# A change to a kernel

A Trainium2 kernel in raw Bass. Each change is traced through the code before it is run; then its result is given, and at the end why.

## The inputs

From the reference program:

~~~python
D_MODEL = 1024
BATCH = 1
SEQ = 512
DEPTH = 2
CHUNK = 64
N_META = 16
BLOCK_Q = 128
EPS = 1e-6
SB_HEADS = 8
SB_HEAD_DIM = D_MODEL // 16
SB_WIDTH = SB_HEADS * SB_HEAD_DIM
CONV_CH = D_MODEL // 2
CONV_K = 3
IN_COLS = 3 * SB_WIDTH + 3 * CONV_CH
POOL_WINDOWS = (2, 4, 8, 16)
POOL_CH = D_MODEL // len(POOL_WINDOWS)
PEER_HEADS = 8
PEER_NKEYS = 128
PEER_N = PEER_NKEYS * PEER_NKEYS
PEER_TOPK = 16
PEER_HALF = 128
PEER_TOKEN_BLOCK = 128
N_EVEN = (DEPTH + 1) // 2
N_ODD = DEPTH // 2
kernel_name = 'hybrid_stickbreak_conv_pool_peer_encoder'
_drawn_inputs = setup_inputs
def setup_inputs(seed: int = 0) -> dict:
    key = jax.random.key(seed)
    ks = jax.random.split(key, 16)
    f32 = jnp.float32
    nrm = lambda k, shape, scale: jax.random.normal(k, shape, f32) * scale
    gain = lambda k, shape: 1.0 + 0.02 * jax.random.normal(k, shape, f32)
    return {
        'x': nrm(ks[0], (BATCH, SEQ, D_MODEL), 1.0),
        'meta_tokens': nrm(ks[1], (N_META, D_MODEL), 1.0),
        'even_norm_g': gain(ks[2], (N_EVEN, D_MODEL)),
        'even_w_in': nrm(ks[3], (N_EVEN, D_MODEL, IN_COLS), D_MODEL ** -0.5),
        'even_q_norm_g': gain(ks[4], (N_EVEN, SB_HEAD_DIM)),
        'even_k_norm_g': gain(ks[5], (N_EVEN, SB_HEAD_DIM)),
        'even_conv_w': nrm(ks[6], (N_EVEN, CONV_K, CONV_CH), CONV_K ** -0.5),
        'even_w_out': nrm(ks[7], (N_EVEN, SB_WIDTH + CONV_CH, D_MODEL), (SB_WIDTH + CONV_CH) ** -0.5),
        'odd_norm_g': gain(ks[8], (N_ODD, D_MODEL)),
        'odd_pool_w': nrm(ks[9], (N_ODD, len(POOL_WINDOWS), POOL_CH, POOL_CH), POOL_CH ** -0.5),
        'odd_pool_scale': gain(ks[10], (N_ODD, D_MODEL)),
        'ffn_norm_g': gain(ks[11], (DEPTH, D_MODEL)),
        'peer_w_query': nrm(ks[12], (DEPTH, D_MODEL, PEER_HEADS * 2 * PEER_HALF), D_MODEL ** -0.5),
        'peer_sub_keys': nrm(ks[13], (DEPTH, 2, PEER_HEADS, PEER_NKEYS, PEER_HALF), PEER_HALF ** -0.5),
        'peer_u': nrm(ks[14], (DEPTH, PEER_N, D_MODEL), D_MODEL ** -0.5),
        'peer_v': nrm(ks[15], (DEPTH, PEER_N, D_MODEL), PEER_HEADS ** -0.5),
    }
def setup_inputs(seed=0):
    import zlib
    import numpy as np
    out = dict(_drawn_inputs(seed))
    spreads = {}
    factors = {'even_q_norm_g': 4.287,
     'even_k_norm_g': 3.897,
     'odd_norm_g': 10.816,
     'odd_pool_scale': 10.066,
     'ffn_norm_g': 2.998}
    for name, (base, spread) in spreads.items():
        noise = np.random.default_rng([zlib.crc32(name.encode()), seed]).standard_normal(out[name].shape)
        drawn = base * np.exp(spread * noise) if base else spread * noise
        out[name] = __import__('jax').numpy.asarray(drawn.astype(out[name].dtype))
    for name, factor in factors.items():
        out[name] = (out[name] * factor).astype(out[name].dtype)
    return out
~~~

## The kernel

This version passes the check below. Parts that the changes do not touch are left out, as marked.

~~~python
import numpy as np
import concourse.bass as bass
from concourse import mybir
from contextlib import ExitStack
F32 = mybir.dt.float32
BF16 = mybir.dt.bfloat16
U32 = mybir.dt.uint32
ALU = mybir.AluOpType
ACT = mybir.ActivationFunctionType
AX = mybir.AxisListType
P = 128
D = 1024
KD = D // P
META = 16
SEQ = 512
XT = SEQ // P
TILES = XT + 1
HEADS = 8
DH = 64
# ... lines 20 to 25 left out
CHUNK = 16
TILE_CHUNKS = P // CHUNK
PAIRS = TILE_CHUNKS // 2
CHUNKS = 1 + 2 * XT * TILE_CHUNKS
# ... lines 30 to 32 left out
LISTS = 4
# ... lines 34 to 46 left out
def wait(eng, sem, value):
    if not (isinstance(value, int) and value <= 0):
# ... lines 49 to 51 left out
def first_piece(job):
    return 0 if isinstance(job, int) and job == 0 else PAIRS * job - (PAIRS - 1)
def rows_of(tile):
    return META if tile == XT else P
def cols_of(tile):
    return slice(SEQ, SEQ + META) if tile == XT else slice(P * tile, P * tile + P)
def program(nc, x, meta_tokens, even_norm_g, even_w_in, even_q_norm_g, even_k_norm_g, even_conv_w,
# ... lines 59 to 62 left out
    with ctx:
        def sem(name):
            return ctx.enter_context(nc.semaphore(name))
        def sb(name, shape, dt=F32, where=ctx):
            return where.enter_context(nc.sbuf_tensor(name, shape, dt))
        hres = sb("hres", [P, TILES, D])
        ident = sb("ident", [P, P])
        eps_col = sb("eps_col", [P, 1])
        ss = sb("ss", [P, TILES])
        rstd = sb("rstd", [P, TILES])
        nt_a = sb("newton_a", [P, 80])
        nt_b = sb("newton_b", [P, 80])
        psum = ctx.enter_context(nc.psum_tensor("psum", [P, 8, 512], F32))
        with mixer:
            def sbm(name, shape, dt=F32):
                return sb(name, shape, dt, mixer)
            hT = sbm("hT", [P, KD, SEQ + META])
# ... lines 80 to 83 left out
            qkv = sbm("qkv", [P, TILES, 3, GROUP])
            w_ring = sbm("w_ring", [P, 2, KD, GROUP])
            catT = sbm("catT", [P, KD, SEQ + META])
            qs = [sbm(f"qs{i}", [P, TILES, DH]) for i in range(2)]
            ks = [sbm(f"ks{i}", [P, TILES, DH]) for i in range(2)]
            vs = [sbm(f"vs{i}", [P, TILES, DH]) for i in range(2)]
# ... lines 90 to 93 left out
            ssqk = sbm("ssqk", [P, TILES, 16])
            rqk = sbm("rqk", [P, TILES, 16])
            even_g = sbm("even_g", [P, KD])
# ... lines 97 to 106 left out
            w_out_sb = w_ring[:, :, :, :].rearrange("p a k n -> p (a k n)").rearrange("p (k n) -> p k n", k=KD)
        wq = sb("wq", [P, KD, 2 * D])
# ... lines 109 to 118 left out
        hbT = sb("hbT", [P, KD, P])
# ... lines 120 to 128 left out
        cand = sb("cand", [P, 512])
# ... lines 130 to 140 left out
        top_i = sb("top_i", [P, P])
        soft = sb("soft", [P, P])
        soft_sum = sb("soft_sum", [P, HEADS])
        soft_r = sb("soft_r", [P, HEADS])
        idxT = sb("idxT", [P, CHUNKS * CHUNK], U32)
        gateT = sb("gateT", [P, CHUNKS * CHUNK])
        idx_u = [sb(f"idx_u{i}", [P, CHUNK], U32) for i in range(2)]
        idx_v = [sb(f"idx_v{i}", [P, CHUNK], U32) for i in range(2)]
# ... lines 149 to 155 stand in the diff
        zeros = sb("zeros", [P, 512], BF16)
        parts_dram = nc.dram_tensor("parts_dram", [CHUNKS, PARTS, CHUNK, D], BF16, kind="Internal").ap()
        bc = [psum[:, 0:2, :], psum[:, 2:4, :]]
        y_ps = psum[:, 4:6, :]
        FA, FB = psum[:, 6, :], psum[:, 7, :]
        s_x = [sem(f"x_loaded{t}") for t in range(TILES)]
        s_small = sem("small_loaded")
        s_win = [sem(f"w_in_loaded{i}") for i in range(2)]
# ... lines 164 to 194 left out
        s_proj = sem("out_projected")
        s_mix = sem("mixer_added")
# ... lines 197 to 217 left out
        s_topk = sem("topk_step")
        s_routed = sem("two_heads_routed")
# ... lines 220 to 223 left out
        s_gateT = sem("gates_transposed")
        s_idx = sem("tile_routed")
# ... lines 226 to 250 left out
        Z_AT = {3: (0, 0), 2: (0, P), 1: (1, 0), 0: (2, 0), XT: (3, 0)}
        Z_META = (1, 384)
        SEGMENTS = [(slice(0, 1), 0, 384), (slice(1, 2), 0, 400), (slice(2, 4), 0, 512)]
        def z_cols(t, b):
            bank, at = Z_AT[b]
            return t[:, bank, at:at + (512 if b == XT else SEQ - P * b)]
# ... lines 257 to 262 left out
        def newton(dve, steps, guess, total, n, result, last):
            w = guess.shape[-1]
            a, b = nt_a[0:guess.shape[0], 0:w], nt_b[0:guess.shape[0], 0:w]
            steps.did(nc.vector.tensor_scalar(a, total, 1.0 / n, EPS, ALU.mult, ALU.add))
# ... lines 267 to 272 left out
            nc.vector.tensor_tensor(result, guess, b, ALU.mult).then_inc(last, 1)
        META_ROWS = hres[0:META, XT, :]
        def mixer_sync(sp_):
            for t in range(XT):
                sp_.dma_start(hres[:, t, :], x[0, P * t:P * t + P, :]).then_inc(s_x[t], 16)
            sp_.dma_start(hres[0:META, XT, :], meta_tokens[:, :]).then_inc(s_x[XT], 16)
            w_in = even_w_in[0].rearrange("(k p) n -> p k n", p=P)
            for g in range(6):
                if g >= 2:
                    if g - 2 < 3:
                        sp_.wait_ge(s_qkv_ps, TILES * (g - 1))
# ... lines 284 to 296 left out
            sp_.dma_start(w_out_sb, even_w_out[0].rearrange("(k p) n -> p k n", p=P)).then_inc(s_wout, 16)
        SMALL = 6 * 16
        def wq_sync(sp_, layer, k0, k1):
            if layer == 0:
                if k0 == 0:
                    sp_.wait_ge(s_fm_ps, 12)
                    sp_.wait_ge(s_conv, 8)
                    sp_.wait_ge(s_ssqk, TILES)
# ... lines 305 to 307 left out
            elif k0 == 0:
                sp_.wait_ge(s_q_ps, first_piece(5))
# ... lines 310 to 314 left out
        def keys_sync(sp_, layer, half):
            if half == 0:
# ... lines 317 to 319 left out
                else:
                    sp_.wait_ge(s_q_ps, first_piece(5))
# ... lines 322 to 329 left out
        def odd_weights_sync(sp_):
            sp_.wait_ge(s_proj, 2 * TILES)
# ... lines 332 to 336 left out
        def save_parts(sp_, job, chunk, n_tokens):
            sp_.wait_ge(s_parts, job + 1)
            n = n_tokens // CHUNK
            for i in range(PARTS):
                sp_.dma_start(parts_dram[bass.ds(chunk, n), i, :, :], part[i][0:n_tokens, :]).then_inc(s_saved, 16)
            sp_.wait_ge(s_saved, 16 * PARTS * (job + 1))
            apart(sp_)
        def fetch_parts(sp_, u, par):
            wait(sp_, s_dot, CHUNK * (u - 1))
            sp_.dma_start(hparts[:, par, :], parts_dram[bass.ds(u, 1), :, :, :].rearrange("u a t d -> (u a t) d")).then_inc(s_fetched[par], 16)
# ... lines 347 to 411 left out
        def mixer_tensor(pe):
            pe.wait_ge(s_const, MIXER_CONSTANTS)
            for i, t in enumerate(range(TILES)):
                n = rows_of(t)
# ... lines 416 to 418 left out
                for k in range(KD):
                    last = nc.tensor.transpose(psum[:, 2 * (i % 2) + k // 4, n * (k % 4):n * (k % 4) + n],
                                               xn[0:n, i % 2, P * k:P * k + P], ident[0:n, 0:n])
                last.then_inc(s_xnT, 1)
            pe.wait_ge(s_hT, 2 * TILES)
            for g in range(3):
                pe.wait_ge(s_win[g % 2], 16 * (g // 2 + 1))
                for t in range(TILES):
                    i = TILES * g + t
                    if i >= 4:
                        pe.wait_ge(s_qkv, i - 3)
                    n = rows_of(t)
                    for k in range(KD):
                        last = nc.tensor.matmul(psum[0:n, 4 + i % 4, :], hT[:, k, cols_of(t)], w_ring[:, g % 2, k, :],
                                                start=(k == 0), stop=(k == KD - 1))
                    last.then_inc(s_qkv_ps, 1)
            pe.wait_ge(s_qkv, 3 * TILES)
            for g in range(3):
                pe.wait_ge(s_win[(g + 3) % 2], 16 * ((g + 3) // 2 + 1))
                for m in range(4):
# ... lines 439 to 444 left out
                    for k in range(KD):
                        w = w_ring[:, (g + 3) % 2, k, P * m:P * m + P]
                        nc.tensor.matmul(psum[:, 4 + 2 * (i % 2), :], w, hT[:, k, 0:SEQ], start=(k == 0), stop=(k == KD - 1))
                        last = nc.tensor.matmul(psum[:, 5 + 2 * (i % 2), 0:META], w, hT[:, k, SEQ:SEQ + META],
                                                start=(k == 0), stop=(k == KD - 1))
                    last.then_inc(s_fm_ps, 1)
            pe.wait_ge(s_fm_u, 8)
            def transpose_qk(h, par):
# ... lines 453 to 455 left out
                for i, src in enumerate((qs[par], ks[par])):
                    for t in range(TILES):
                        n = rows_of(t)
                        bank = 4 * par + 2 * i + t // XT
                        at = P * (t % XT)
                        last = nc.tensor.transpose(psum[0:DH, bank, at:at + n], src[0:n, t, :], ident[0:n, 0:n])
                last.then_inc(s_qkT_ps, 1)
            def scores(h, par):
                pe.wait_ge(s_qkT, 4 * h + 4)
                for b in KEY_BLOCKS + [XT]:
                    bank, at = Z_AT[b]
                    q0 = 0 if b == XT else P * b
                    nc.tensor.matmul(psum[:, 4 * par + bank, at:at + SEQ - q0], kT[par][:, P * b:P * b + P],
                                     qT[par][:, q0:SEQ], start=(at == 0), stop=True, skip_group_check=True)
                nc.tensor.matmul(psum[:, 4 * par + Z_META[0], Z_META[1]:Z_META[1] + META], kT[par][:, SEQ:SEQ + P],
                                 qT[par][:, SEQ:SEQ + META], start=False, stop=True,
                                 skip_group_check=True).then_inc(s_z, 1)
            def add(bank, cols, lhsT, rhs):
                return nc.tensor.matmul(psum[:, bank, cols], lhsT, rhs, start=False, stop=True, skip_group_check=True)
            def subtract_later(h, par, segment):
                pe.wait_ge(s_sp, 3 * h + segment + 1)
                for b in ((3, 2), (1,), (0,))[segment]:
                    bank, at = Z_AT[b]
                    bank += 4 * par
                    end = at + SEQ - P * b
                    add(bank, slice(at, end), neg_tri[:, :], z_cols(sp[par], b))
                    if b + 1 < XT:
                        add(bank, slice(at + P, end), neg_rest[:, :], z_cols(sp[par], b + 1))
                    last = add(bank, slice(at, at + P), ident_b[:, :], neg[:, :])
                if segment == 1:
                    bank, cols = 4 * par + Z_META[0], slice(Z_META[1], Z_META[1] + META)
                    add(bank, cols, neg_tri[0:META, :], sp[par][0:META, Z_META[0], cols])
                    last = add(bank, cols, ident_b[:, :], neg[:, 0:META])
                if segment == 2:
                    add(4 * par + 3, slice(0, SEQ), neg_tri[0:META, :], sp[par][0:META, 3, :])
                    last = add(4 * par + 3, slice(0, SEQ), neg_ones[:, :], z_cols(sp[par], 0))
                last.then_inc(s_S, 1)
            def attend(h, par):
                pe.wait_ge(s_v_in, h + 1)
                for segment, blocks in enumerate(((3, 2), (1,), (0, XT))):
                    pe.wait_ge(s_w, 3 * h + segment + 1)
                    for b in blocks:
                        q0, rows = (0, META) if b == XT else (P * b, P)
                        last = nc.tensor.matmul(psum[0:DH, 4 * par, q0:SEQ], vs[par][0:rows, b, :],
                                                z_cols(wts, b)[0:rows, :], start=(b == 3), stop=True, skip_group_check=True)
                nc.tensor.matmul(psum[0:DH, 4 * par + 1, 0:META], vs[par][0:META, XT, :],
                                 wts[0:META, Z_META[0], Z_META[1]:Z_META[1] + META], start=True, stop=True).then_inc(s_av, 1)
            def head(h, par, more=True):
                if more:
# ... lines 505 to 507 left out
                if more:
# ... lines 509 to 511 left out
            transpose_qk(0, 0)
            scores(0, 0)
            with pe.Fori(0, HEADS // 2 - 1) as pair:
                head(2 * pair, 0)
                head(2 * pair + 1, 1)
            head(HEADS - 2, 0)
            head(HEADS - 1, 1, more=False)
            pe.wait_ge(s_att, 2 * HEADS)
# ... lines 520 to 542 stand in the diff
            a = Steps(act, s_act)
            for t in range(TILES):
                n = rows_of(t)
                act.wait_ge(s_x[t], 16)
                a.did(nc.scalar.activation(sp[t % 2][0:n, 0:2, :].rearrange("p a b -> p (a b)"),
                                           hres[0:n, t, :], ACT.Square, accum_out=ss[0:n, t:t + 1]))
                a.settle()
            a.did(nc.scalar.activation(rstd[:, :], ss[:, :], ACT.Ln, scale=1.0 / D, bias=eps_col[:, :]))
            a.settle()
            nc.scalar.activation(rstd[:, :], rstd[:, :], ACT.Exp, scale=-0.5).then_inc(s_ss, 1)
            for g in range(3):
                for t in range(TILES):
                    i = TILES * g + t
                    n = rows_of(t)
                    act.wait_ge(s_qkv_ps, i + 1)
                    nc.scalar.copy(qkv[0:n, t, g, :], psum[0:n, 4 + i % 4, :]).then_inc(s_qkv, 1)
            for i in range(8):
                act.wait_ge(s_fm_ps, i + 1)
                dst = gate_b[:, i, :] if i < 4 else conv_in[:, i - 4, 2:2 + META + SEQ]
                nc.scalar.copy(dst[:, META:META + SEQ], psum[:, 4 + 2 * (i % 2), :]).then_inc(s_fm_a, 1)
                nc.scalar.copy(dst[:, 0:META], psum[:, 5 + 2 * (i % 2), 0:META]).then_inc(s_fm_a, 1)
            act.wait_ge(s_ssqk, TILES)
# ... lines 565 to 567 left out
            def take_v(h, par):
                if not (isinstance(h, int) and h < 2):
                    act.wait_ge(s_av, h - 1)
                nc.scalar.copy(vs[par][:, :, :], qkv[:, :, 2, bass.ts(h, DH)]).then_inc(s_v_in, 1)
            def copy_qk(h, par):
                act.wait_ge(s_qkT_ps, h + 1)
                for i, (dst, gain) in enumerate(((qT[par], qg8), (kT[par], kg))):
                    bank = 4 * par + 2 * i
                    nc.scalar.activation(dst[:, 0:SEQ], psum[0:DH, bank, :], ACT.Copy, scale=gain[:, 0:1]).then_inc(s_qkT, 1)
                    nc.scalar.activation(dst[:, SEQ:SEQ + META], psum[0:DH, bank + 1, 0:META], ACT.Copy,
# ... lines 578 to 580 left out
            def log_terms(h, par, first, end):
                if first == 0:
                    act.wait_ge(s_z, h + 1)
                for func, segment, after in LOG_STEPS[first:end]:
                    banks, c0, c1 = SEGMENTS[segment]
                    dst = sp[par][:, banks, c0:c1]
                    src = dst
                    if func == ACT.Abs:
                        src = psum[:, banks.start + 4 * par:banks.stop + 4 * par, c0:c1]
                    else:
                        act.wait_ge(s_log, 9 * h + after)
                    nc.scalar.activation(dst, src, func, scale=-1.0 if func == ACT.Exp else 1.0,
                                         bias=1.0 if func == ACT.Ln else 0.0).then_inc(s_log, 1)
            def weights(h, par, segment):
                act.wait_ge(s_S, 3 * h + segment + 1)
                banks, c0, c1 = SEGMENTS[segment]
                nc.scalar.activation(wts[:, banks, c0:c1], psum[:, banks.start + 4 * par:banks.stop + 4 * par, c0:c1],
                                     ACT.Exp).then_inc(s_w, 1)
            def copy_out(h, par, block):
                act.wait_ge(s_av, h + 1)
                rows = slice(DH * par, DH * par + DH)
                nc.scalar.copy(catT[rows, block, 0:SEQ], psum[0:DH, 4 * par, :]).then_inc(s_att, 1)
                nc.scalar.copy(catT[rows, block, SEQ:SEQ + META], psum[0:DH, 4 * par + 1, 0:META]).then_inc(s_att, 1)
            def head(h, par, block, more=True, take=True):
                if more:
# ... lines 606 to 608 left out
                if more:
                    log_terms(h + 1, 1 - par, 0, 6)
                weights(h, par, 2)
                if more:
# ... lines 613 to 616 left out
                if more:
# ... lines 618 to 622 left out
            with act.Fori(0, HEADS // 2 - 1) as pair:
# ... lines 624 to 626 left out
            head(HEADS - 1, 1, HEADS // 2 - 1, more=False, take=False)
        def mixer_vector(dve):
# ... lines 629 to 634 left out
            for t in range(TILES):
                n = rows_of(t)
# ... lines 637 to 639 left out
                nc.vector.tensor_scalar(xn[0:n, t % 2, :], hres[0:n, t, :], rstd[0:n, t:t + 1], None, ALU.mult).then_inc(s_xn, 1)
                dve.wait_ge(s_xnT, t + 1)
                for half in range(2):
                    nc.vector.tensor_tensor(hT[:, 4 * half:4 * half + 4, cols_of(t)],
                                            psum[:, 2 * (t % 2) + half, 0:4 * n].rearrange("p (k n) -> p k n", k=4),
# ... lines 645 to 647 left out
            dve.wait_ge(s_xnT, TILES)
            for t in range(TILES):
                n = rows_of(t)
                dve.wait_ge(s_qkv, TILES + t + 1)
# ... lines 652 to 656 left out
                nc.vector.tensor_reduce(ssqk[0:n, t, :], xn[0:n, t % 2, :].rearrange("p (h c) -> p h c", c=DH), AX.X,
                                        ALU.add).then_inc(s_ssqk, 1)
# ... lines 659 to 661 left out
            for m in range(4):
# ... lines 663 to 665 left out
                for c0, c1, src in ((META, META + SEQ, psum[:, 4 + 2 * (m % 2), :]), (0, META, psum[:, 5 + 2 * (m % 2), 0:META])):
# ... lines 667 to 673 left out
                for i in (1, 2):
                    d.did(nc.vector.scalar_tensor_tensor(out=conv_y[:, :], in0=cin[:, i:i + n], scalar=conv_w[:, i, m:m + 1],
                                                         in1=conv_y[:, :], op0=ALU.mult, op1=ALU.add))
                    d.settle()
                nc.vector.tensor_tensor(catT[:, 4 + m, 0:SEQ], conv_y[:, META:n], gate_b[:, m, META:n], ALU.mult).then_inc(s_conv, 1)
                nc.vector.tensor_tensor(catT[:, 4 + m, SEQ:SEQ + META], conv_y[:, 0:META], gate_b[:, m, 0:META],
# ... lines 680 to 683 left out
            def scale_qk(h, par):
                if not (isinstance(h, int) and h < 2):
                    dve.wait_ge(s_qkT_ps, h - 1)
                for i, dst in enumerate((qs[par], ks[par])):
                    scale = rqk[:, :, bass.ds(h + HEADS * i, 1)].to_broadcast([P, TILES, DH])
                    nc.vector.tensor_tensor(dst[:, :, :], qkv[:, :, i, bass.ts(h, DH)], scale, ALU.mult).then_inc(s_qk_in, 1)
            def softplus(h, par):
                s = Steps(dve, s_dve, before + HEAD_STEPS * h)
                for segment, logs in enumerate((6, 8, 9)):
                    banks, c0, c1 = SEGMENTS[segment]
                    dve.wait_ge(s_log, 9 * h + logs)
                    s.did(nc.vector.scalar_tensor_tensor(out=sp[par][:, banks, c0:c1],
                                                         in0=psum[:, banks.start + 4 * par:banks.stop + 4 * par, c0:c1], scalar=0.0,
                                                         in1=sp[par][:, banks, c0:c1], op0=ALU.max, op1=ALU.add))
# ... lines 698 to 711 left out
                    v = z_cols(sp[par], b)[:, P:]
                    nc.vector.tensor_tensor(v, v, z_cols(sp[par], b + 1), ALU.add).then_inc(s_sp, 1)
                assert s.n == HEAD_STEPS
            scale_qk(0, 0)
            scale_qk(1, 1)
            with dve.Fori(0, HEADS // 2 - 1) as pair:
                for hh in range(2):
                    softplus(2 * pair + hh, hh)
# ... lines 720 to 726 stand in the diff
            if layer and not half:
                pe.wait_ge(s_routed, first_piece(5) + 1)
                pe.wait_ge(s_idx, 5)
            for i in range(8):
                last = nc.tensor.transpose((FA, FB)[i // 4][:, P * (i % 4):P * (i % 4) + P],
                                           raw_keys(layer, half)[:, i, :], ident[:, :])
            last.then_inc(s_keys_ps, 1)
        def keys_scalar(act, layer, half):
            lists = keysT[:, :, :].rearrange("c (h a) k -> c a h k", a=2)
            act.wait_ge(s_keys_ps, 2 * layer + half + 1)
            for p_ in range(2):
                nc.scalar.copy(lists[:, p_, 4 * half:4 * half + 4, :],
# ... lines 739 to 748 left out
        def transposed_scalar(act, job, n):
            act.wait_ge(s_hbT_ps, job + 1)
            for half in range(2):
                nc.scalar.copy(hbT[:, 4 * half:4 * half + 4, 0:n],
                               (FA, FB)[half][:, 0:4 * n].rearrange("p (k n) -> p k n", k=4)).then_inc(s_hbT, 1)
        def norm_vector(dve, job, n, src, layer):
            dve.wait_ge(s_hguess, job + 1)
            newton(dve, Steps(dve, s_hnewton, (NEWTON + 1) * job), rstd[0:n, 0:1], ss[0:n, 0:1], D, rstd[0:n, 0:1], s_hnewton)
            dve.wait_ge(s_hnewton, (NEWTON + 1) * (job + 1))
            dve.wait_ge(s_ffng, 16 * (layer + 1))
            dve.wait_ge(s_keys_ps, 2)
            nc.vector.scalar_tensor_tensor(out=hb[0:n, :], in0=src, scalar=rstd[0:n, 0:1], in1=ffn_g[0:n, :],
                                           op0=ALU.mult, op1=ALU.mult).then_inc(s_hb, 1)
            dve.wait_ge(s_hb, job + 1)
        def split_vector(dve, job, n, step):
            if step == 1:
                dve.wait_ge(s_hbT_ps, job + 1)
            if step:
                dve.wait_ge(s_split, SPLIT * job + step)
            if step % 2 == 0:
                nc.vector.tensor_copy(part[step // 2][0:n, :], hb[0:n, :]).then_inc(s_split if step < SPLIT else s_parts, 1)
            else:
                nc.vector.tensor_tensor(hb[0:n, :], hb[0:n, :], part[step // 2][0:n, :], ALU.subtract).then_inc(s_split, 1)
        def start_tensor(pe, job, n, layer):
# ... lines 773 to 780 stand in the diff
            for k in range(KD):
                last = nc.tensor.transpose((FA, FB)[k // 4][:, n * (k % 4):n * (k % 4) + n], hb[0:n, P * k:P * k + P],
                                           ident[0:n, 0:n])
            last.then_inc(s_hbT_ps, 1)
        def query_tensor(pe, piece, s, n, k0, k1, dst):
            for k in range(k0, k1):
                ins = nc.tensor.matmul(dst[0:n, :], hbT[:, k, 0:n], wq[:, k, bass.ts(s, 512)],
                                       start=(k == 0), stop=(k == KD - 1))
            if k1 == KD:
                ins.then_inc(s_q_ps, 1)
        def query_scalar(act, piece, n, src):
            act.wait_ge(s_q_ps, piece + 1)
            nc.scalar.copy(q_sb[0:n, :], src[0:n, :]).then_inc(s_q, 1)
        def queryT_tensor(pe, piece, n):
            pe.wait_ge(s_q, piece)
            apart(pe)
            for i in range(LISTS):
                last = nc.tensor.transpose(FB[:, n * i:n * i + n], q_sb[0:n, P * i:P * i + P], ident[0:n, 0:n])
            last.then_inc(s_qT_ps, 1)
        def queryT_scalar(act, piece, n):
            act.wait_ge(s_qT_ps, piece)
            nc.scalar.copy(q_T[:, :, 0:n], FB[:, 0:LISTS * n].rearrange("p (a n) -> p a n", a=LISTS)).then_inc(s_qT, 1)
        GROUPS = HEADS // 2
        META_BANKS = [psum[:, 4 + g, :] for g in range(GROUPS)]
        META_Q = [gateT[0:META, 0:512], gateT[0:META, 512:1024], q_sb[0:META, :], work[0:META, :]]
        metaT = q_T[:, :, :].rearrange("p a n -> p (a n)")[:, 0:LISTS * GROUPS * META]
        def meta_queries_tensor(pe):
            pe.wait_ge(s_hbT, 2)
            for g in range(GROUPS):
                for k in range(KD):
                    last = nc.tensor.matmul(META_BANKS[g][0:META, :], hbT[:, k, 0:META], wq[:, k, 512 * g:512 * g + 512],
                                            start=(k == 0), stop=(k == KD - 1))
                last.then_inc(s_meta_q_ps, 1)
            for g in range(GROUPS):
                pe.wait_ge(s_meta_q, g + 1)
                for i in range(LISTS):
                    at = META * (LISTS * g + i)
                    last = nc.tensor.transpose(QUERY_BANK[:, at:at + META], META_Q[g][:, P * i:P * i + P], ident[0:META, 0:META])
            last.then_inc(s_q_ps, 1)
        def meta_scores_tensor(pe):
            pe.wait_ge(s_qT, 1)
            for i in range(LISTS * GROUPS):
                at = P * (i % LISTS)
                last = nc.tensor.matmul(META_BANKS[i // LISTS][0:META, at:at + P], metaT[:, META * i:META * i + META],
                                        keysT[:, i, :], start=True, stop=True)
            last.then_inc(s_sc, 1)
        def meta_scalar(act):
            for g in range(GROUPS):
                act.wait_ge(s_meta_q_ps, g + 1)
                nc.scalar.copy(META_Q[g], META_BANKS[g][0:META, :]).then_inc(s_meta_q, 1)
            act.wait_ge(s_q_ps, 1)
            nc.scalar.copy(metaT, QUERY_BANK[:, 0:LISTS * GROUPS * META]).then_inc(s_qT, 1)
            act.wait_ge(s_cleared, 1)
            act.wait_ge(s_sc, 1)
            for g in range(GROUPS):
                nc.scalar.copy(cand[32 * g:32 * g + META, :], META_BANKS[g][0:META, :]).then_inc(s_spread, 1)
        def meta_tail_tensor(pe):
            pe.wait_ge(s_gate, 1)
            w = 2 * TOPK
            nc.tensor.transpose(META_BANKS[1][0:w, 0:P], soft[:, 0:w], ident[:, :])
            nc.tensor.transpose(META_BANKS[1][0:w, P:2 * P], top_i[:, 0:w], ident[:, :]).then_inc(s_gateT, 1)
        def meta_tables_scalar(act):
# ... lines 843 to 854 stand in the diff
                lists = keysT[:, bass.ds(LISTS * s + i, 1), :].rearrange("p a k -> p (a k)")
                last = nc.tensor.matmul(FA[0:n, P * i:P * i + P], q_T[:, i, 0:n], lists, start=True, stop=True)
            last.then_inc(s_sc, 1)
        s_read = sem("key_scores_read")
        s_meta_q_ps = sem("meta_queries_multiplied")
        s_meta_q = sem("meta_queries_copied")
        s_cleared = sem("meta_rows_cleared")
        s_spread = sem("meta_rows_spread")
        s_routed_in = sem("key_numbers_as_floats")
        s_onehot = sem("onehot_step")
        def topk_stages(dve, piece, s, n, meta=False):
            c = Steps(dve, s_topk, TOPK_STEPS * piece)
            e = Steps(dve, s_onehot, 8 * piece)
            r = slice(0, n)
            lists = [(cand if meta else FA)[r, P * i:P * i + P] for i in range(LISTS)]
            works = [work[r, P * i:P * i + P] for i in range(LISTS)]
            cands = [cand[r, 256 * h:256 * h + 256] for h in range(2)]
            cworks = [work[r, 256 * h:256 * h + 256] for h in range(2)]
            cand4 = cand[r, :].rearrange("p (h a b) -> p h a b", h=2, a=TOPK)
# ... lines 874 to 879 left out
            def numbers8(vals, idx, src, dst, done=None):
# ... lines 881 to 884 left out
                for i in range(len(src)):
                    ins = nc.vector.match_replace(dst[i], vals[r, i, 0:8], src[i], -3e38)
# ... lines 887 to 890 left out
            def next8(vals, dst):
                c.settle()
                apart(dve)
                for i in range(len(dst)):
                    c.did(nc.vector.max(vals[r, i, 8:16], dst[i]))
            def next_numbers8(vals, idx, dst):
                c.settle()
                apart(dve)
                for i in range(len(dst)):
                    c.did(nc.vector.max_index(idx[r, i, 8:16], vals[r, i, 8:16], dst[i]))
            def lists_best():
                if meta:
                    dve.wait_ge(s_spread, GROUPS)
                else:
                    dve.wait_ge(s_sc, piece + 1)
# ... lines 906 to 908 left out
            def lists_numbers():
                numbers8(sv, si, lists, works, s_read)
                dve.wait_ge(s_read, piece + 1)
            def sums():
                c.settle()
                v = sv[r, :, :].rearrange("p (h a) k -> p h a k", a=2)
                for h in range(2):
                    c.did(nc.vector.tensor_tensor(cand4[:, h], v[:, h, 0, :].unsqueeze(2).to_broadcast([n, TOPK, TOPK]),
                                                  v[:, h, 1, :].unsqueeze(1).to_broadcast([n, TOPK, TOPK]), ALU.add))
                nc.vector.tensor_copy(sif[r, :, :], si[r, :, :]).then_inc(s_routed_in, 1)
            def split_places():
                c.settle()
                nc.vector.tensor_copy(top_s[r, bass.ts(s, 2 * TOPK)], tv[r, :, :].rearrange("p a b -> p (a b)"))
# ... lines 922 to 928 left out
            def look_up():
                e.settle()
                dve.wait_ge(s_routed_in, piece + 1)
# ... lines 932 to 935 left out
            def add_up():
                e.settle()
                nc.vector.tensor_reduce(ia[r, :, :], cand4, AX.X, ALU.add)
                c.did(nc.vector.tensor_reduce(ib[r, :, :], work4, AX.X, ALU.add))
            def number():
                c.settle()
                nc.vector.scalar_tensor_tensor(out=top_i[r, bass.ts(s, 2 * TOPK)], in0=ia[r, :, :].rearrange("p a b -> p (a b)"),
                                               scalar=float(NKEYS), in1=ib[r, :, :].rearrange("p a b -> p (a b)"),
                                               op0=ALU.mult, op1=ALU.add).then_inc(s_routed, 1)
                dve.wait_ge(s_routed, piece + 2)
# ... lines 946 to 950 left out
        def logits_vector(dve, job, n, heads=HEADS):
            r = slice(0, n)
            dve.wait_ge(s_routed, first_piece(job + 1) + 1)
# ... lines 954 to 956 left out
        def gates_vector(dve, job, n, heads=HEADS):
            r = slice(0, n)
# ... lines 959 to 961 left out
            c.did(nc.vector.tensor_reduce(soft_sum[r, 0:heads], s3, AX.X, ALU.add))
# ... lines 963 to 966 left out
        def tables_vector(dve, job, n, col, layer):
            dve.wait_ge(s_gateT, job + 1)
            nc.vector.tensor_copy(gateT[:, bass.ds(col, n)], FB[:, 0:n])
            nc.vector.tensor_scalar(idxT[:, bass.ds(col, n)], FB[:, P:P + n], float(EXPERTS * layer), None,
                                    ALU.add).then_inc(s_idx, 1)
        def tail_scalar(act, job, n, heads=HEADS):
            act.wait_ge(s_exp_in, job + 1)
            nc.scalar.activation(soft[0:n, 0:TOPK * heads], soft[0:n, 0:TOPK * heads], ACT.Exp).then_inc(s_exp, 1)
        def tail_tensor(pe, job, n):
# ... lines 976 to 978 left out
            nc.tensor.transpose(FB[:, P:P + n], top_i[0:n, :], ident[0:n, 0:n]).then_inc(s_gateT, 1)
# ... lines 980 to 1003 left out
        def pool_diff_tensor(pe, k, job):
# ... lines 1005 to 1008 left out
            pe.wait_ge(s_routed, first_piece(job) + 1)
            pe.wait_ge(s_idx, job)
            pe.wait_ge(s_keys, 8)
            for c in range(KD):
                dst = (FA, FB)[c // 4][:, P * (c % 4):P * (c % 4) + P]
                nc.tensor.matmul(dst, hb[:, P * c:P * c + P], band[:, c // 2, :], start=True, stop=False)
                last = nc.tensor.matmul(dst, prev[:, P * c:P * c + P], band_prev[:, c // 2, :], start=False, stop=True)
            last.then_inc(s_dT_ps, 1)
        def pool_mix_tensor(pe, k):
            pe.wait_ge(s_dT, 2 * k)
            for g in range(4):
                for c in range(2):
                    last = nc.tensor.matmul((FA, FB)[g // 2][:, 256 * (g % 2):256 * (g % 2) + 256], hbT[:, 2 * g + c, :],
                                            pool_w[:, g, c, :], start=(c == 0), stop=(c == 1))
            last.then_inc(s_py, 1)
        def pool_scalar(act, k):
# ... lines 1025 to 1028 left out
            nc.scalar.copy(prev[:, :], hb[:, :]).then_inc(s_prev, 1)
        def pool_vector(dve, k, dst):
# ... lines 1031 to 1036 left out
            nc.vector.tensor_tensor(dst, dst, hb[:, :], ALU.add).then_inc(s_padd, 1)
# ... lines 1038 to 1092 left out
        def stage_u(act, u, par):
            wait(act, s_dot, CHUNK * (u - 1))
            apart(act)
            nc.scalar.copy(idx_u[par][:, :], idxT[:, bass.ds(CHUNK * u, CHUNK)]).then_inc(s_idx_u, 1)
        def stage_v(act, v, par):
            wait(act, s_acc, CHUNK * (v - 1))
            apart(act)
            nc.scalar.copy(idx_v[par][:, :], idxT[:, bass.ds(CHUNK * v, CHUNK)]).then_inc(s_idx_v, 1)
# ... lines 1101 to 1145 left out
        def take_sum(dve, tiles, dst, n):
            dve.wait_ge(s_y, tiles + 1)
            nc.vector.tensor_tensor(dst, dst, y_ps[0:n, :, :].rearrange("p a b -> p (a b)"), ALU.add).then_inc(s_yadd, 1)
            dve.wait_ge(s_yadd, tiles + 1)
        def tile_of(slot, n=P):
            return hres[0:n, bass.ds(slot, 1), :].rearrange("p a d -> p (a d)")
        LAST = 2 * XT - 1
        QUERY_BANK = psum[:, 4, :]
# ... lines 1154 to 1167 left out
        def routing_scalar(act, job, s):
            p0 = first_piece(job) + 2 * s
            first = [(5, lambda: query_scalar(act, p0, P, FA)), (7, lambda: queryT_scalar(act, p0, P)),
                     (15, lambda: query_scalar(act, p0 + 1, P, FA))]
            second = [(1, lambda: queryT_scalar(act, p0 + 1, P))]
            return first, second
        def routing_vector(dve, job, s):
            p0 = first_piece(job) + 2 * s
            a = topk_stages(dve, p0, 2 * s, P)
            b = topk_stages(dve, p0 + 1, 2 * s + 1, P)
# ... lines 1178 to 1193 left out
        def start_stages_vector(dve, job, k, src):
# ... lines 1195 to 1198 left out
            return pooling + [(at, lambda: norm_vector(dve, job, P, src, 0 if k is None else 1))] + \
# ... lines 1200 to 1202 left out
        def _(sp_):
            mixer_sync(sp_)
            wq_sync(sp_, 0, 0, WQ_EARLY)
            wq_sync(sp_, 0, WQ_EARLY, KD)
# ... lines 1207 to 1222 left out
            with sp_.Fori(0, 2) as j:
                with sp_.Fori(0, PAIRS) as s:
                    pair(j, s)
                save(j)
            with sp_.Fori(0, 2) as s:
# ... lines 1228 to 1234 left out
            wq_sync(sp_, 1, 5, KD)
# ... lines 1236 to 1238 left out
            with sp_.Fori(3, 6) as j:
                with sp_.Fori(0, PAIRS) as s:
                    pair(j, s)
                save(j)
            with sp_.Fori(0, PAIRS) as s:
                pair(LAST - 1, s)
            with sp_.Fori(0, PAIRS - 2) as s:
# ... lines 1246 to 1248 left out
            sp_.dma_start(out[0].rearrange("(t p) d -> p t d", p=P), hres[:, 0:XT, :]).then_inc(s_out, 16)
            sp_.wait_ge(s_out, 16)
        @block.gpsimd
        def _(pool):
# ... lines 1253 to 1255 left out
            pool.wait_ge(s_proj, 2 * TILES)
# ... lines 1257 to 1263 left out
            with pool.Fori(0, LAST) as j:
                with pool.Fori(0, PAIRS) as s:
                    pair(j, s)
            with pool.Fori(0, PAIRS - 1) as s:
                pair(LAST, s)
            gather_pool(pool, None, CHUNKS - 2, 1)
            gather_pool(pool, None, CHUNKS - 1, 0)
        @block.scalar
        def _(act):
            mixer_scalar(act)
            act.wait_ge(s_mix, 2)
            norm_scalar(act, 0, META, META_ROWS)
# ... lines 1276 to 1290 stand in the diff
            def pair(j, s, first=(), second=(), stage_last=True):
                u = TILE_CHUNKS * j + 3 + 2 * s
                stage_u(act, u + 1, 0)
                stage_v(act, u - 1, 0)
                gelu_scalar(act, u - 1)
                columns_scalar(act, u - 2, 1, 2 * CHUNK * s, first)
                if stage_last:
# ... lines 1298 to 1301 left out
            def iteration(j, start=(), keys=()):
                with act.Fori(0, 2) as s:
                    pair(j, s, *routing_scalar(act, j + 2, s))
                pair(j, 2, [(1, lambda: tail_scalar(act, j + 2, P))], keys)
                act.wait_ge(s_idx, j + 3)
                pair(j, 3, start)
            act.wait_ge(s_idx, 2)
            stage_u(act, 0, 0)
            stage_u(act, 1, 1)
            act.wait_ge(s_mix, 2 * TILES)
            norm_scalar(act, 2, P, tile_of(1))
# ... lines 1313 to 1321 left out
            pool_norm_scalar(act, 0, 3, META, META_ROWS)
            with act.Fori(0, 2) as j:
                iteration(j, start_stages_scalar(act, j + 3, None, tile_of(j + 2)))
            iteration(2, start_stages_scalar(act, 5, 1, tile_of(0)),
                      [(4, lambda: keys_scalar(act, 1, 0)), (11, lambda: keys_scalar(act, 1, 1))])
            with act.Fori(3, 6) as j:
                iteration(j, start_stages_scalar(act, j + 3, j - 1, tile_of(j - 2)))
            iteration(LAST - 1)
            with act.Fori(0, PAIRS - 2) as s:
                pair(LAST, s)
            pair(LAST, PAIRS - 2, stage_last=False)
            stage_v(act, CHUNKS - 1, 0)
            gelu_scalar(act, CHUNKS - 1)
            columns_scalar(act, CHUNKS - 2, 1, 2 * CHUNK * (PAIRS - 1))
            columns_scalar(act, CHUNKS - 1, 0, 2 * CHUNK * (PAIRS - 1) + CHUNK)
        @block.vector
        def _(dve):
            mixer_vector(dve)
            dve.wait_ge(s_iota, 1)
            nc.vector.memset(tv[:, :, :], 0.0).then_inc(s_routed, 1)
# ... lines 1342 to 1369 stand in the diff
                dots_vector(dve, u + 1, 0, second)
            def iteration(j, layer, start=()):
                job = j + 2
                with dve.Fori(0, 2) as s:
                    pair(j, s, *routing_vector(dve, job, s))
                pair(j, 2, [(0, lambda: logits_vector(dve, job, P)), (2, lambda: gates_vector(dve, job, P)),
                            (4, lambda: tables_vector(dve, job, P, META + P * (j + 1), layer))])
                pair(j, 3, start)
                take_sum(dve, j + 1, tile_of(j % XT), P)
            dots_vector(dve, 0, 0, first=True)
            norm_vector(dve, 2, P, tile_of(1), 0)
            dots_vector(dve, 1, 1, [(2 + i, lambda i=i: split_vector(dve, 2, P, i)) for i in range(SPLIT + 1)])
            dots_vector(dve, 2, 0)
            take_sum(dve, 0, META_ROWS, META)
            pool_norm_vector(dve, 0, META, META_ROWS)
            with dve.Fori(0, 2) as j:
                iteration(j, 0, start_stages_vector(dve, j + 3, None, tile_of(j + 2)))
            iteration(2, 0, start_stages_vector(dve, 5, 1, tile_of(0)))
            with dve.Fori(3, 6) as j:
                iteration(j, 1, start_stages_vector(dve, j + 3, j - 1, tile_of(j - 2)))
            iteration(LAST - 1, 1)
            with dve.Fori(0, PAIRS - 1) as s:
                pair(LAST, s)
            gelu_weights(dve, CHUNKS - 1, 0)
            take_sum(dve, LAST + 1, tile_of(XT - 1), P)
        @block.tensor
        def _(pe):
# ... lines 1397 to 1424 stand in the diff
                fetched = PAIRS * j + 1 + s
                experts_tensor(pe, u, u - 2, 1, fetched + 1, first)
                experts_tensor(pe, u + 1, u - 1, 0, fetched + 2, second)
            def iteration(j, start=(), keys=()):
                open_sum(pe, j + 1)
                with pe.Fori(0, 2) as s:
                    pair(j, s, *routing_tensor(pe, j + 2, s))
# ... lines 1432 to 1435 left out
            pe.wait_ge(s_mix, 2 * TILES)
# ... lines 1437 to 1442 left out
            with pe.Fori(0, 2) as j:
# ... lines 1444 to 1446 left out
            with pe.Fori(3, 6) as j:
# ... lines 1448 to 1450 left out
            with pe.Fori(0, PAIRS - 1) as s:
# ... lines 1452 to 1470 left out
~~~

## The check

Each version is built for the chip and then run in the instruction-level simulator with its race detector on. The run must end, and the outputs must be finite and agree with the reference within bounds. A version can fail by a data race, a semaphore race, a deadlock, NaN or inf, wrong values, a read of memory that it has not written, or a refusal by the build. The simulator fills memory that was never written with NaN and refuses most reads of bytes that still belong to an earlier tile. The race detector takes semaphore waits and drains, with what follows from them, as order. Queue order serves between TensorE's matmuls and transposes, except in the row-tile case below; on another engine it does not order a compute instruction's write after an earlier compute instruction's read, whatever the distance. It also counts as data races, when nothing orders them, two engines on one PSUM bank and 32-partition quadrant, reads included; two matmuls from different row tiles of one tiling mode into one bank and quadrant; and two Pool instructions in which different Q7 cores both read or both write the same 16 partitions, the cores being counted from each operand's start partition. A wait on an engine's compute instruction covers its earlier compute instructions. Most reads of SBUF or PSUM bytes last written under another tensor's name are refused, padding included.

## Change 1, to the kernel above

~~~diff
--- before.py
+++ after.py
@@ -149,7 +149,7 @@
         dot = [sb(f"dot{i}", [P, CHUNK]) for i in range(2)]
         weight = [sb(f"weight{i}", [P, CHUNK]) for i in range(2)]
         ga = sb("ga", [P, CHUNK])
-        gb_ = sb("gb", [P, CHUNK])
+        meta_tables = sb("meta_tables", [P, 2 * META])
         ge = sb("ge", [P, CHUNK])
         gx = sb("gx", [P, CHUNK])
         strip = sb("strip", [P, 2 * P - 1])
@@ -520,23 +520,21 @@
             pe.wait_ge(s_conv, 8)
             pe.wait_ge(s_wout, 16)
             project_tensor(pe, 0)
+            project_tensor(pe, 1)
         PROJECTED = [XT] + list(range(XT))
-        def project_tensor(pe, place):
-            t = PROJECTED[place]
-            for half in range(2):
-                i = 2 * place + half
-                if i >= 4:
-                    pe.wait_ge(s_mix, i - 3)
-                for k in range(KD):
-                    last = nc.tensor.matmul(psum[0:rows_of(t), i % 4, :], catT[:, k, cols_of(t)],
-                                            w_out_sb[:, k, 512 * half:512 * half + 512], start=(k == 0), stop=(k == KD - 1))
-                last.then_inc(s_proj, 1)
-        def add_projected(dve, place, dst, n):
-            for half in range(2):
-                dve.wait_ge(s_proj, 2 * place + half + 1)
-                bank = psum[0:n, bass.ds((2 * place + half) % 4, 1), :].rearrange("p a b -> p (a b)")
-                v = dst[:, 512 * half:512 * half + 512]
-                nc.vector.tensor_tensor(v, v, bank, ALU.add).then_inc(s_mix, 1)
+        def project_tensor(pe, i):
+            t, half = PROJECTED[i // 2], i % 2
+            if i >= 4:
+                pe.wait_ge(s_mix, i - 3)
+            for k in range(KD):
+                last = nc.tensor.matmul(psum[0:rows_of(t), i % 4, :], catT[:, k, cols_of(t)],
+                                        w_out_sb[:, k, 512 * half:512 * half + 512], start=(k == 0), stop=(k == KD - 1))
+            last.then_inc(s_proj, 1)
+        def add_projected(dve, i):
+            dve.wait_ge(s_proj, i + 1)
+            t, c = PROJECTED[i // 2], slice(512 * (i % 2), 512 * (i % 2) + 512)
+            v = hres[0:rows_of(t), t, c]
+            nc.vector.tensor_tensor(v, v, psum[0:rows_of(t), i % 4, :], ALU.add).then_inc(s_mix, 1)
         def mixer_scalar(act):
             nc.scalar.preload_act_table_set("natural_log_exp_and_others")
             act.wait_ge(s_const, MIXER_CONSTANTS)
@@ -720,7 +718,8 @@
                     scale_qk(2 * pair + hh + 2, hh)
             softplus(HEADS - 2, 0)
             softplus(HEADS - 1, 1)
-            add_projected(dve, 0, META_ROWS, META)
+            add_projected(dve, 0)
+            add_projected(dve, 1)
         def keys_tensor(pe, layer, half):
             pe.wait_ge(s_keys_raw[half], 32 * (layer + 1))
             wait(pe, s_keys, 2 * (2 * layer + half))
@@ -773,8 +772,10 @@
             pe.wait_ge(s_hb, job + 1)
             pe.wait_ge(s_keys, 4 * (layer + 1))
             pe.wait_ge(s_wq, 16 * KD * (layer + 1))
-            pe.wait_ge(s_routed, first_piece(job) + 1)
-            if not (isinstance(job, int) and job <= 1):
+            if isinstance(job, int) and job == 1:
+                pe.wait_ge(s_spread, GROUPS)
+            elif not isinstance(job, int) or job > 1:
+                pe.wait_ge(s_routed, first_piece(job) + 1)
                 pe.wait_ge(s_idx, job)
             wait(pe, s_hbT, 2 * job)
             wait(pe, s_qT, first_piece(job))
@@ -843,12 +844,12 @@
             act.wait_ge(s_gateT, 1)
             both = META_BANKS[1][0:2 * TOPK, 0:2 * P].rearrange("p (a n) -> p a n", a=2)
             for g in range(GROUPS):
-                nc.scalar.copy(cand[32 * g:32 * g + 32, 0:2 * META].rearrange("p (a n) -> p a n", a=2),
+                nc.scalar.copy(meta_tables[32 * g:32 * g + 32, :].rearrange("p (a n) -> p a n", a=2),
                                both[:, :, 32 * g:32 * g + META]).then_inc(s_spread, 1)
         def meta_tables_vector(dve):
             dve.wait_ge(s_spread, 2 * GROUPS)
-            nc.vector.tensor_copy(gateT[:, 0:META], cand[:, 0:META])
-            nc.vector.tensor_scalar(idxT[:, 0:META], cand[:, META:2 * META], 0.0, None, ALU.add).then_inc(s_idx, 1)
+            nc.vector.tensor_copy(gateT[:, 0:META], meta_tables[:, 0:META])
+            nc.vector.tensor_scalar(idxT[:, 0:META], meta_tables[:, META:2 * META], 0.0, None, ALU.add).then_inc(s_idx, 1)
         def scores_tensor(pe, piece, s, n):
             pe.wait_ge(s_qT, piece + 1)
             for i in range(LISTS):
@@ -1276,15 +1277,17 @@
             keys_scalar(act, 0, 0)
             keys_scalar(act, 0, 1)
             transposed_scalar(act, 0, META)
-            meta_scalar(act)
             act.wait_ge(s_mix, 4)
             norm_scalar(act, 1, P, tile_of(0))
-            tail_scalar(act, 0, P, 2)
+            meta_scalar(act)
             transposed_scalar(act, 1, P)
             query_scalar(act, 1, P, QUERY_BANK)
+            queryT_scalar(act, 1, P)
+            tail_scalar(act, 0, P, 2)
+            query_scalar(act, 2, P, QUERY_BANK)
             meta_tables_scalar(act)
-            queryT_scalar(act, 1, P)
-            with act.Fori(1, PAIRS) as s:
+            queryT_scalar(act, 2, P)
+            with act.Fori(2, PAIRS) as s:
                 query_scalar(act, first_piece(1) + s, P, QUERY_BANK)
                 queryT_scalar(act, first_piece(1) + s, P)
             tail_scalar(act, 1, P)
@@ -1342,28 +1345,29 @@
             dve.wait_ge(s_routed, 1)
             nc.vector.memset(cand[:, :], 0.0).then_inc(s_cleared, 1)
             norm_vector(dve, 0, META, META_ROWS, 0)
-            add_projected(dve, 1, tile_of(0), P)
+            add_projected(dve, 2)
+            add_projected(dve, 3)
             for i in range(SPLIT + 1):
                 split_vector(dve, 0, META, i)
+            norm_vector(dve, 1, P, tile_of(0), 0)
             for stage in topk_stages(dve, 0, 0, P, meta=True):
                 stage()
-            norm_vector(dve, 1, P, tile_of(0), 0)
             logits_vector(dve, 0, P, 2)
             for i in range(SPLIT + 1):
                 split_vector(dve, 1, P, i)
             gates_vector(dve, 0, P, 2)
-            add_projected(dve, 2, tile_of(1), P)
-            meta_tables_vector(dve)
-            with dve.Fori(0, 2) as s:
+            for s in range(PAIRS):
                 for stage in topk_stages(dve, first_piece(1) + s, s, P):
                     stage()
-                add_projected(dve, s + 3, tile_of(s + 2), P)
-            with dve.Fori(2, PAIRS) as s:
-                for stage in topk_stages(dve, first_piece(1) + s, s, P):
-                    stage()
+                if s + 1 < PAIRS:
+                    add_projected(dve, 4 + s)
+                if s == 0:
+                    meta_tables_vector(dve)
             logits_vector(dve, 1, P)
             gates_vector(dve, 1, P)
             tables_vector(dve, 1, P, META, 0)
+            for i in range(3 + PAIRS, 2 * TILES):
+                add_projected(dve, i)
             def pair(j, s, first=(), second=()):
                 u = TILE_CHUNKS * j + 3 + 2 * s
                 dots_vector(dve, u, 1, first)
@@ -1397,28 +1401,27 @@
             mixer_tensor(pe)
             keys_tensor(pe, 0, 0)
             keys_tensor(pe, 0, 1)
-            project_tensor(pe, 1)
+            project_tensor(pe, 2)
+            project_tensor(pe, 3)
             start_tensor(pe, 0, META, 0)
             meta_queries_tensor(pe)
             meta_scores_tensor(pe)
-            project_tensor(pe, 2)
-            pe.wait_ge(s_spread, GROUPS)
             start_tensor(pe, 1, P, 0)
             pe.wait_ge(s_hbT, 4)
             query_tensor(pe, first_piece(1), 0, P, 0, KD, QUERY_BANK)
-            meta_tail_tensor(pe)
             def piece(s, more=True):
                 queryT_tensor(pe, first_piece(1) + s, P)
                 pe.wait_ge(s_read, first_piece(1) + s)
                 scores_tensor(pe, first_piece(1) + s, s, P)
                 if more:
                     query_tensor(pe, first_piece(1) + s + 1, s + 1, P, 0, KD, QUERY_BANK)
-            piece(0)
-            project_tensor(pe, 3)
-            piece(1)
-            project_tensor(pe, 4)
-            piece(2)
-            piece(3, more=False)
+            for s in range(PAIRS):
+                piece(s, more=s + 1 < PAIRS)
+                project_tensor(pe, 4 + s)
+                if s == 0:
+                    meta_tail_tensor(pe)
+            for i in range(4 + PAIRS, 2 * TILES):
+                project_tensor(pe, i)
             tail_tensor(pe, 1, P)
             def pair(j, s, first=(), second=()):
                 u = TILE_CHUNKS * j + 3 + 2 * s
~~~

### Trace

1. The diff, in order.
- `gb_` [P,16] becomes `meta_tables` [P,32].
- `project_tensor` and `add_projected` take a half-tile index i from 0 to 9 (bank i % 4, `s_proj`, `s_mix`); the mixer issues halves 0 and 1 on both engines.
- `start_tensor` for job 1 waits `s_spread` 4 instead of `s_routed` 2 and `s_idx` (job 0 now waits neither).
- `meta_tables_scalar` and `meta_tables_vector` move from `cand` to `meta_tables`.
- Scalar: `norm_scalar(1)` goes before `meta_scalar`; `tail_scalar(0)` and `meta_tables_scalar` go among the pieces.
- Vector: `norm_vector(1)` goes before the meta top-k; `meta_tables_vector` goes after the first piece's top-k; the additions spread out.
- Tensor: `meta_tail_tensor` goes after `piece(0)` and half 4; the projections spread out.

2. `meta_tables`. Four copies write partitions 32g to 32g+31 for g = 0..3, each 2 × 16 = 32 columns, so all 128 × 32 elements are written. The reader waits `dve.wait_ge(s_spread, 2 * GROUPS)` = 8. Four increments come from `meta_scalar` and four from these copies, all on one engine. Every byte is written before it is read, and the growth is 64 bytes per partition. The starts 0, 32, 64 and 96 are quadrant starts, and the Scalar engine may read PSUM. This closes.

3. Projection halves. i = 0..3 use banks 0..3. i = 4 waits `s_mix` 1 and reuses bank 0; i = 7 waits 4; i = 9 waits 6 and reuses bank 1. Addition i reads bank i % 4 after `s_proj` i + 1. Vector issues 0,1; 2,3; then 4,5,6 after pieces s = 0,1,2; then `range(3 + PAIRS, 2 * TILES)` = 7,8,9. Tensor issues 0,1; 2,3; 4..7 in the piece loop; then 8,9. Each index occurs once, ascending, and the total on `s_mix` is 10. PROJECTED[0] is XT, so halves 0,1 are the meta rows and 2,3 are tile 0, which matches `act.wait_ge(s_mix, 2)` and 4.

4. Can the projections deadlock with `tail_tensor(pe, 1, P)`, which comes after halves 8 and 9? Those need `s_mix` 5 and 6, that is additions 4 and 5, which Vector makes after pieces s = 0 and s = 1, before `logits_vector(dve, 1, P)`. `tables_vector` waits `s_gateT` 2 from the tail, and only additions 7..9 lie behind it; nothing before the tail needs them. No cycle here.

5. `start_tensor(1)`. It writes FA and FB (banks 6, 7), which were META_BANKS[2] and [3]. Their last readers are the `cand` copies in `meta_scalar`, counted by `s_spread` 4. The meta top-k reads `cand`, not FA, through `(cand if meta else FA)`, so losing `s_routed` 2 leaves no reader uncovered there. The following query goes to bank 4, META_BANKS[0], read before the same count. This closes.

6. `norm_vector(1)` right behind `split_vector(0)`. It writes `hb`, which the last split step reads. `newton` stands between them, and the wait on `s_hnewton` covers the earlier Vector instructions. Tensor's reads of `hb` were covered by the `s_hbT_ps` wait in split step 1. `norm_scalar`'s scratch and waits are in left-out lines. Its `rstd` write follows `s_mix` 4, whose additions follow `norm_vector(0)` and its wait on `s_hb`.

7. Progress around the meta tail.
- `piece(0)` transposes after `s_q` 1, waits `s_read` 1 (meta top-k), then after `s_qT` 2 its scores raise `s_sc` to 2.
- Scalar does `queryT_scalar(1)`, then `tail_scalar(0)` on `s_exp_in` 1 from `logits_vector(0)`, then `query_scalar(2)` on `s_q_ps` 3.
- Vector's `gates_vector(0)` follows that exponential, so `s_gate` reaches 1.
- Tensor does query 2, half 4, then `meta_tail_tensor`; Scalar's `meta_tables_scalar` gets `s_gateT` 1.
- Tensor's piece 1 then needs `s_read` 2 from Vector's first real top-k, which needs only `s_sc` 2.
All of it advances.

8. What the meta tail reads. After `pe.wait_ge(s_gate, 1)` it reads `soft[:, 0:w]` and `top_i[:, 0:w]` with w = 2 * TOPK = 32, all 128 partitions. The next writer of `top_i[:, 0:32]` is the top-k of piece 1, called with s = 0: `number()` has `out=top_i[r, bass.ts(s, 2 * TOPK)]`, which is columns 0..31 on rows 0..127, the very same bytes.

Before the change, Vector ran `meta_tables_vector` first. It waits `s_spread` 8, which Scalar raises only after `act.wait_ge(s_gateT, 1)`, and so the write followed Tensor's read. Now the loop runs all stages of piece 1 and only then `if s == 0: meta_tables_vector(dve)`.

9. Does another wait in that top-k order the write after the read? `lists_best` waits `s_sc` ≥ 2, raised by `scores_tensor` in `piece(0)`, which Tensor issues before query 2, half 4 and the meta tail. The others, `s_read`, `s_topk`, `s_onehot`, `s_routed_in` and `s_routed`, are Vector's own progress. `s_gate` orders the tail after the gates, not before `number()`. `add_projected(dve, 4)` waits on half 4, which precedes the tail, and comes after the stages anyway. Some stage lines are left out, but the printed tables path takes its `s_gateT` wait outside top-k, in `tables_vector`. So the transpose's read and `number()`'s write are unordered. The Trainium skill's architecture page says engines run in parallel and meet only through semaphores.

10. The neighbours of that fault. `soft` is next written by job 1's `logits_vector`, after `meta_tables_vector`, so that read is covered. `cand` is reused by piece 1 for `sums`, but the tables no longer live there. Bank 5, the tail's destination, is read by Scalar after `s_gateT` 1 and is not otherwise written in this stretch.

11. Weighing. The projections, the PSUM banks and the new buffer hold, and no cycle appears. The one fault is the write-after-read on `top_i[:, 0:32]` between Vector and Tensor. In time Tensor probably reads first, since the top-k is long, so values may well be right; but no semaphore makes the order, and a race detector counts that on every schedule. The forecast is a data race on `top_i`.

Verdict before the run: it fails with a data race (chance of passing: 6 in 100).

### Result

The version failed with a data race.

~~~text
RaceCondition: Single-core race (core 0)
WRITE(top_i) without proper synchronization with prior op READ(top_i) which is PE instruction #810, but this WRITE is only synchronized with PE instructions through #792.
Prior Instruction I-12134 :  PE Matmult out=[dt.float32@psum_set+2688:[[4096, 32], [1, 128]]] in=[dt.float32@ident_set:[[128, 128], [1, 128]], dt.float32@top_i_set:[[128, 128], [1, 32]]] start_tensor_calc=True stop_tensor_calc=True is_transpose=True tile_size=(128, 32) tile_position=(0, 0)  update:S[gates_transposed]++1
Current Instruction I-6454 : DVE TensorScalarPtr wait:S[topk_step]>=68 out=[dt.float32@top_i_set:[[128, 128], [1, 32]]] in=[dt.float32@ia_set:[[32, 128], [1, 32]], 128, dt.float32@ib_set:[[32, 128], [1, 32]]] op0=AluOpType.mult reverse0=False op1=AluOpType.add reverse1=False apply_transpose=False is_tensor_scalar_addr=False is_scalar_tensor_tensor=True is_tensor_tensor_scan=False negate_second_output=False  update:S[two_heads_routed]++1
~~~

## Trying a fix

Steps 8 and 9 found this. PE #810 is the `top_i` transpose in `meta_tail_tensor`; the DVE write is piece 1's `number()`, ordered only through PE #792. The repair needs `s_gateT` 1 before that write; inside `number()`, the earlier top-k stages stay ahead of it.

~~~diff
--- before.py
+++ after.py
@@ -941,4 +941,6 @@
             def number():
                 c.settle()
+                if isinstance(piece, int) and piece == 1:
+                    dve.wait_ge(s_gateT, 1)
                 nc.vector.scalar_tensor_tensor(out=top_i[r, bass.ts(s, 2 * TOPK)], in0=ia[r, :, :].rearrange("p a b -> p (a b)"),
                                                scalar=float(NKEYS), in1=ib[r, :, :].rearrange("p a b -> p (a b)"),
~~~

`s_gateT` reaches 1 on the transpose that reads `top_i`, so `number()` follows that read. Tensor reaches it after `s_read` 1, `s_mix` 1 and `s_gate` 1, none of which needs piece 1's numbers, so no cycle forms. The Python loop makes `piece` the integer 1, and no counts change. The main risk is a second fault hidden behind this one, perhaps in memory shared with mixer tensors whose waits are left out. Chance of passing: 80 in 100.

The patched version passed the check.

The run confirms that the wait orders `number()` after the transpose and that the check finds no second fault; the patched version was not run on a chip. The patch cures the fault. It gives up only the overlap of that one write, and of `add_projected(dve, 4)` behind it, with the meta tail; the moved tables and spread projections stay. The guard picks piece 1 alone, the one `number()` call that the move left uncovered.

## Why change 1 failed

The rule, from the check's text and the message, is that a write on one engine needs a semaphore path from the other engine's last read of the same bytes; a likely finishing time is no order. Before the change `meta_tables_vector`, placed ahead of the piece's top-k, gave that path through Scalar's copies. A chip has the same missing order: were the transpose late, meta expert numbers would be overwritten. How often is not run.

The trace in hindsight. The forecast was right, and steps 8 and 9 decided it. One detail in step 1 is false: `start_tensor` for job 1 did not wait `s_idx` before the change, since the old code skipped that wait for integer jobs up to 1; it waited `s_routed` 2, and `pe.wait_ge(s_spread, GROUPS)` stood just before the call. The forecast does not rest on it. Step 6 left `norm_scalar` to left-out lines, and step 9 rested partly on unprinted top-k stages; the message settles the latter, since it finds no later path from PE to the write. The patched version's pass bears out the conclusions of steps 2 to 7 for the simulator: projection halves, `meta_tables`, the `start_tensor` wait and progress. Step 11's remark that values may well be right is not run.

To carry over. When a consumer's wait is moved later on an engine, check each write that it used to stand in front of, here `number()` on `top_i`, for another wait that covers the other engine's last read or write of the same bytes, and each read for one that covers its last write.
